# A change to a kernel

A Trainium2 kernel in raw Bass. Each change is traced through the code before it is run; then its result is given, and at the end why.

## The inputs

From the reference program:

~~~python
D_MODEL = 1024
BATCH = 1
SEQ = 256
DEPTH = 1
D_MIX = D_MODEL
HEAD_DIM = 64
G_WIDTH = D_MIX // 4
R_WIDTH = 3 * D_MIX // 8
M_WIDTH = D_MIX - G_WIDTH - R_WIDTH
G_HEADS = G_WIDTH // HEAD_DIM
R_HEADS = R_WIDTH // HEAD_DIM
M_HEADS = M_WIDTH // HEAD_DIM
CHUNK = 128
W_LORA = 64
A_LORA = 64
G_LORA = 128
CONV_K = 3
G_PROJ = 2 * G_WIDTH
R_PROJ = 3 * R_WIDTH + W_LORA + A_LORA + G_LORA
M_PROJ = 4 * M_WIDTH + 4 * M_HEADS
P_IN = G_PROJ + R_PROJ + M_PROJ
N_EXPERTS = 32
TOP_K = 4
D_FF = D_MODEL
SWIGLU_LIMIT = 7.0
SWIGLU_ALPHA = 1.702
MOE_BLOCK = 256
LN_EPS = 1e-5
RWKV_GN_EPS = 64e-5
DEEPNORM_ALPHA = (2 * DEPTH) ** 0.25
DEEPNORM_BETA = (8 * DEPTH) ** -0.25
kernel_name = 'hybrid_gmlp_rwkv7_mlstm_moe_encoder'
~~~

The reference program's inputs, by name, type and shape:

~~~text
x: float32 [1, 256, 1024]
w_in: float32 [1, 1024, 3480]
gmlp_ln_g: float32 [1, 256]
gmlp_ln_b: float32 [1, 256]
gmlp_ws: float32 [1, 4, 128, 128]
gmlp_bs: float32 [1, 4, 128]
rwkv_mu: float32 [1, 2, 1408]
rwkv_w0: float32 [1, 2, 384]
rwkv_w2: float32 [1, 2, 64, 384]
rwkv_a0: float32 [1, 2, 384]
rwkv_a2: float32 [1, 2, 64, 384]
rwkv_g2: float32 [1, 128, 384]
rwkv_k_k: float32 [1, 384]
rwkv_k_a: float32 [1, 384]
rwkv_r_k: float32 [1, 6, 64]
rwkv_ln_g: float32 [1, 384]
rwkv_ln_b: float32 [1, 384]
mlstm_conv_w: float32 [1, 3, 768]
mlstm_conv_b: float32 [1, 768]
mlstm_gate_b: float32 [1, 24]
mlstm_ln_g: float32 [1, 384]
w_out: float32 [1, 1024, 1024]
ln1_g: float32 [1, 1024]
ln1_b: float32 [1, 1024]
router_w: float32 [1, 1024, 32]
router_b: float32 [1, 32]
exp_w1: float32 [1, 32, 1024, 2048]
exp_b1: float32 [1, 32, 2048]
exp_w2: float32 [1, 32, 1024, 1024]
exp_b2: float32 [1, 32, 1024]
ln2_g: float32 [1, 1024]
ln2_b: float32 [1, 1024]
~~~

## The kernel

This version passes the check below. Parts that the changes do not touch are left out, as marked.

~~~python
import numpy as np
import concourse.bass as bass
from concourse import mybir
from contextlib import ExitStack
P = 128
D = 1024
S = 256
KD = D // P
NCH = S // P
HD = 64
RH = 6
RW = RH * HD
NP = RH // 2
# ... lines 14 to 23 left out
LEVELS = (1, 2, 4, 8, 16, 32, 64)
NL = len(LEVELS)
KAPPA = float(np.exp(-0.5))
ALPHA = 2.0 ** 0.25
LN_EPS = 1e-5
GN_EPS = 64e-5
BIG = 1e30
C_ID, C_TRI0, C_ONES, C_IOTA = 0, P, 2 * P, 3 * P
NKEEP = 4 * P
# ... lines 33 to 38 stand in the diff
NCONST = C_SELM + RH * P
def constants():
    c = np.zeros((P, NCONST), np.float32)
    i = np.arange(P)
    row, col = i[:, None], i[None, :]
    c[:, C_ID:C_ID + P] = row == col
    c[:, C_TRI0:C_TRI0 + P] = row < col
    c[:, C_BONE:C_BONE + P] = row // HD == col // HD
    for d in range(2):
        before = (row < col) if d == 0 else (row > col)
        o = C_MASK2 + 3 * P * d
        c[:, o:o + P] = before
# ... lines 51 to 58 stand in the diff
    c[:, C_ONES:C_ONES + P] = 1.0
    c[:, C_IOTA:C_IOTA + P] = np.arange(P)[None, :] % SLOTS
    return c
ROWS = {}
# ... lines 63 to 68 left out
T_TILES = ([("C", 0, "v", 2), ("C", 128, "wa", 0), ("C", 256, "gd", 0)]
# ... lines 70 to 74 left out
NT = len(T_TILES)
# ... lines 76 to 79 left out
def encoder_kernel(nc, t, out, dbg=None):
# ... lines 81 to 86 left out
    with ctx:
        def sem(name):
            return ctx.enter_context(nc.semaphore(name))
# ... lines 90 to 93 left out
        bank = [ctx.enter_context(nc.psum_tensor(f"bank{i}", [P, 512], f32)) for i in range(8)]
# ... lines 95 to 101 left out
        def view(o, *shape):
            n = int(np.prod(shape))
            a = pool_t[:, o:o + n]
            names = "abcd"[:len(shape)]
            if len(shape) == 1:
                return a
            return a.rearrange(f"p ({' '.join(names)}) -> p {' '.join(names)}",
                               **{k: v for k, v in zip(names[1:], shape[1:])})
        def rview(slot, o, *shape):
            n = int(np.prod(shape))
            a = ring[:, slot * SLOT + o:slot * SLOT + o + n]
            names = "abcd"[:len(shape)]
            if len(shape) == 1:
                return a
            return a.rearrange(f"p ({' '.join(names)}) -> p {' '.join(names)}",
                               **{k: v for k, v in zip(names[1:], shape[1:])})
        def pview(b, o, *shape):
            n = int(np.prod(shape))
            a = bank[b][:, o:o + n]
            names = "abcd"[:len(shape)]
            if len(shape) == 1:
                return a
            return a.rearrange(f"p ({' '.join(names)}) -> p {' '.join(names)}",
                               **{k: v for k, v in zip(names[1:], shape[1:])})
        def spread(a, n):
            return a.unsqueeze(len(a.shape)).broadcast_to(list(a.shape) + [n])
        kst = view(carve(NKEEP), NKEEP)
        x_tok = view(carve(2048), NCH, D)
        o_xT = carve(2048)
        xT = view(o_xT, KD, S)
# ... lines 132 to 140 left out
        gam = view(carve(2 * NP), NP, 2)
# ... lines 142 to 150 left out
        o_si1 = carve((NP - 1) * 2 * 2 * S)
# ... lines 152 to 155 left out
        kk = view(o_kk, NP, S)
        g2 = view(carve(RW), RW)
        own = view(carve(11), 11)
        top[0] = o_even + SLOT + KD * NE + NE + 2 * KD - NP * S
        rT = view(carve(768), NP, S)
        bon = view(carve(768), NP, S)
        o_m = top[0]
        o_kT = carve(768)
        kT = view(o_kT, NP, S)
        o_vT = carve(768)
        vT = view(o_vT, NP, S)
# ... lines 167 to 171 left out
        wbuf = view(carve(512), 2, 4, HD)
# ... lines 173 to 189 left out
        kkraw = rview(4, 0, NP, S)
        kksq = rview(4, 768, NP, S)
# ... lines 192 to 194 left out
        row0 = view(o_grp, 2, S)
        row1 = view(o_kT, 2, S)
        row2 = view(o_grp + 512, 2, S)
# ... lines 198 to 207 stand in the diff
        def prep_buffers(o):
            return {name: rview(o, 512 * i, 2, S) for i, name in
                    enumerate(("srel", "exc", "inc", "inv", "kdir", "tmpk"))} | {
                        name: rview(o, 3072 + S * i, S) for i, name in enumerate(("rrk", "kka", "kds"))}
        prep_ = [prep_buffers(slot) for slot in (2, 3, 2)]
        ar_, kt_, bt_ = [], [], []
        for o in (2048, 0):
            ar_.append(rview(4, o, 2, NCH, 2, P))
            kt_.append(rview(4, o + 1024, 2, NCH, P))
            bt_.append(rview(4, o + 1536, 2, NCH, P))
        ar_.append(view(o_si, 2, NCH, 2, P))
        kt_.append(rview(3, 1536, 2, NCH, P))
        bt_.append(rview(3, 2560, 2, NCH, P))
        wout = [rview(h, 0, KD, 512) for h in range(2)]
        top[0] = o_even + SLOT
        assert o_cst == o_xT + SLOT
# ... lines 224 to 257 left out
        w1s = [rview(s, 0, 2, 2 * F) for s in (2, 3, 5, 4)]
        w2s = [rview(h, 0, 4, D) for h in range(2)]
        assert top[0] + SLOT <= POOLN
        w1x = [view(o, 2, 2 * F) for o in (POOLN - SLOT, o_even, o_xT, o_cst)]
        ident = kst[:, C_ID:C_ID + P]
# ... lines 263 to 265 left out
        def scan_const(o, n):
            return cst[:, o - NKEEP:o - NKEEP + n]
        bones = scan_const(C_BONE, P)
        hsel = scan_const(C_HSEL, 2)
        def mask_nq(d):
            return scan_const(C_MASK2 + 3 * P * d, 256)
        def mask_mp(d):
            return scan_const(C_MASK2 + 3 * P * d + P, 256)
        def tri(d, inclusive):
            return scan_const(C_MASK2 + 3 * P * d + P * inclusive, P)
        def gmask(n):
            return scan_const(C_GM + n * P, P)
        def part(a, n, late):
            return a.rearrange("p j (b two m) -> p two (j b) m", two=2, m=LEVELS[n])[:, late]
# ... lines 280 to 293 stand in the diff
            return pcol[:, ROWS[name] + i:ROWS[name] + i + 1]
        LNO = {"gg": (0, GW), "gb": (GW, GW), "rg": (2 * GW, RW), "rb": (2 * GW + RW, RW),
               "mg": (2 * GW + 2 * RW, RW)}
        def wide(a, n):
            return a.unsqueeze(1).broadcast_to([P, n] + list(a.shape[1:]))
# ... lines 299 to 317 left out
        s_proj = sem("proj_tile_done")
        s_base = sem("proj_tile_read_by_act")
# ... lines 320 to 331 left out
        s_ops = sem("scan_operands_ready")
        s_bon = sem("bonus_products_ready")
        s_prod = sem("products_done")
        s_prev = sem("products_evacuated")
        s_nqf = sem("key_products_done")
# ... lines 337 to 342 stand in the diff
        s_a = sem("level_product_done")
        s_g = sem("level_product_masked")
        s_xn = sem("level_update_done")
# ... lines 346 to 444 left out
        def _(sp):
            def load_piece(p):
                _, n, slot = PIECES[p]
                sp.dma_start(rview(slot, 0, KD * n), t["w_in_" + p]).then_inc(s_piece[p], 16)
# ... lines 449 to 451 left out
            sp.dma_start(rview(slot, 0, KD * P), t["w_in_C"][:, 0:KD * P]).then_inc(s_first, 16)
            sp.dma_start(xT[:, 4:8], x_T[:, 4:8]).then_inc(s_xT[1], 16)
            sp.dma_start(rview(slot, KD * P, KD * (n - P)), t["w_in_C"][:, KD * P:]).then_inc(s_piece["C"], 16)
# ... lines 455 to 461 left out
            sp.wait_ge(s_proj, NT)
            load_piece("G")
            sp.wait_ge(s_proj, NT + 2)
            load_piece("H")
            sp.wait_ge(s_proj, NT + 4)
            sp.dma_start(wout[0], w_out[:, :, 0:512]).then_inc(s_wout, 16)
            sp.wait_ge(s_proj, NT + 6)
# ... lines 469 to 508 left out
            sp.wait_ge(s_ops, NP)
            load_slot(0, 2, False)
            load_slot(1, 1, True)
            sp.wait_ge(s_o, NP - 1)
            load_slot(0, 3, False)
            sp.wait_ge(s_o, NP)
            load_slot(0, 0, False)
            sp.wait_ge(s_ot, NP)
# ... lines 517 to 540 left out
            for n in range(4):
# ... lines 542 to 545 left out
                c, cols = n // 2, slice(512 * (n % 2), 512 * (n % 2) + 512)
                sp.dma_start(out_d[:, c, cols], x_tok[:, c, cols]).then_inc(s_out, 16)
            sp.wait_ge(s_out, 16 * 4)
        @block.scalar
        def _(act):
# ... lines 551 to 558 left out
            def base_of(i):
                act.wait_ge(s_proj, i + 1)
                if i >= 2:
                    act.wait_ge(s_shift, i - 1)
                piece, col, kind, j = T_TILES[i]
                if i < NR:
# ... lines 565 to 568 left out
                    A(base[:, i % 2], bank[i % 4][:, 0:S], ACT.Copy, scale=own[:, m:m + 1]).then_inc(s_base, 1)
                else:
                    A(base[:, i % 2], bank[i % 4][:, 0:S], ACT.Identity, bias=par("cb", j),
                      scale=par("cw", 6 + j)).then_inc(s_base, 1)
# ... lines 573 to 602 left out
            A(vtok[:, 0], bank[4][:, 0:RW], ACT.Copy)
            A(vtok[:, 1], bank[5][:, 0:RW], ACT.Copy).then_inc(s_vev, 1)
# ... lines 605 to 607 left out
            A(gate_r[:, 0], bank[6][:, 0:RW], ACT.Copy)
            A(gate_r[:, 1], bank[7][:, 0:RW], ACT.Copy).then_inc(s_vev, 1)
# ... lines 610 to 617 left out
            def key_scales(pt):
# ... lines 619 to 621 left out
                A(b["rrk"], rT[:, pt], ACT.Copy, scale=par("rk", pt))
                A(b["kka"], kT[:, pt], ACT.Copy, scale=par("ka", pt)).then_inc(s_ksc, 1)
# ... lines 624 to 630 left out
            def token_values(j):
                act.wait_ge(s_proj, NT + j + 1)
                A(mv[:, j, :, 0:HD], bank[(NT + j) % 4][:, 0:RW].rearrange("p (h e) -> p h e", h=RH),
                  ACT.Copy).then_inc(s_base, 1)
            def out_gates(j):
                act.wait_ge(s_proj, NT + j + 1)
                b = bank[(NT + j) % 4]
                A(osig[:, j - 2], b[:, 0:RW], ACT.Sigmoid)
                A(gt[:, j - 2], b[:, RW:RW + 24], ACT.Copy).then_inc(s_base, 1)
# ... lines 640 to 645 stand in the diff
            decay_exps(0)
            token_values(0)
            decay_exps(1)
            token_values(1)
# ... lines 650 to 654 left out
            out_gates(3)
            gelu(4)
            nc.scalar.preload_act_table_set("natural_log_exp_and_others")
            act.wait_ge(s_grow, 1)
# ... lines 659 to 664 stand in the diff
                act.wait_ge(s_mb, h + 1)
                if h:
                    act.wait_ge(s_pt, h)
                else:
                    act.wait_ge(s_gcol, 2)
                for d, col, sc, t0, n in ((0, 0, 0, 0, S), (0, S, 1, P, P), (1, 0, 0, 0, P), (1, P, 1, 0, S)):
                    last = A(ebuf[:, d, col:col + n], bank[3][:, S * d + t0:S * d + t0 + n], ACT.Relu,
                             bias=gcolm[:, d, sc, h:h + 1])
                last.then_inc(s_arg, 1)
            def factors(h):
                act.wait_ge(s_arg, h + 1)
# ... lines 676 to 691 stand in the diff
                        for d in range(2):
# ... lines 693 to 699 stand in the diff
                        if pt == 0:
                            act.wait_ge(s_gcol, 1)
                            A(emt, emt, ACT.Exp, scale=-1.0).then_inc(s_gcev, 1)
                        args(2 * pt)
                    if n == 4:
# ... lines 705 to 711 left out
                for step in range(2):
                    for d in range(2):
                        c = d if step == 0 else 1 - d
                        act.wait_ge(s_w, 4 * pt + 2 * step + d + 1)
                        A(wbuf[:, d, c::2], pview(4 * d, 0, 2, HD), ACT.Copy).then_inc(s_wev, 1)
                    if step == 0:
                        factors(2 * pt + 1)
                    for d in range(2):
                        c = d if step == 0 else 1 - d
                        act.wait_ge(s_u, 4 * pt + 2 * step + d + 1)
                        A(ubuf[:, d, c::2], pview(4 * d + 2, 256, 4, HD)[:, c::2], ACT.Copy).then_inc(s_uev, 1)
                    if step == 0:
                        for d in range(2):
                            act.wait_ge(s_h, 2 * pt + d + 1)
                            for h in range(2):
                                hp = slice(HD * h, HD * h + HD)
                                last = A(hst[hp, d, hp], bank[4 * d][hp, 0:HD], ACT.Copy, scale=gam[hp, pt, d:d + 1])
                            last.then_inc(s_hev, 1)
                act.wait_ge(s_o, pt + 1)
                A(oT, pview(3, 0, NCH, P), ACT.Copy).then_inc(s_oTe, 1)
                if pt < NP - 1:
                    identities()
            for g in range(3):
                act.wait_ge(s_gT, g + 1)
                A(xT[:, 2 * g:2 * g + 2, :], pview(g, 0, 2, S), ACT.Copy).then_inc(s_gTe, 1)
# ... lines 737 to 739 left out
            A(xT[:, 6:8, :], pview(3, 0, 2, S), ACT.Copy).then_inc(s_gTe, 1)
# ... lines 741 to 747 left out
            def turned_back(n):
                act.wait_ge(s_x1t, n + 1)
                c, q = n // 2, n % 2
                A(xT[:, 4 * q:4 * q + 4, P * c:P * c + P], pview(n, 0, 4, P), ACT.Copy).then_inc(s_x1e, 1)
# ... lines 752 to 761 left out
            A(xsr, bank[7][:, :], ACT.Copy).then_inc(s_xsr, 1)
            act.wait_ge(s_gtr2, 1)
            A(xs, pview(7, 0, 4, P), ACT.Copy).then_inc(s_xs, 1)
            act.wait_ge(s_moe, 2)
            npass = act.value_load(npass_i[0:1, 0:1], min_val=1, max_val=MAXPASS)
            with act.Fori(0, npass) as p:
                with act.Fori(0, NE) as e:
# ... lines 769 to 772 left out
                    A(xsr, bank[7][:, :], ACT.Copy).then_inc(s_xsr, 1)
                    act.wait_ge(s_gts, it + 1)
                    A(gT, bank[6][:, 0:S], ACT.Copy).then_inc(s_gtev, 1)
                    act.wait_ge(s_htr, it + 1)
                    A(hT, pview(4, 0, 4, P), ACT.Copy).then_inc(s_htev, 1)
                    act.wait_ge(s_gtr2, it + 2)
                    A(xs, pview(7, 0, 4, P), ACT.Copy).then_inc(s_xs, 1)
                    act.wait_ge(s_w2, it * 2 + 2)
                    A(ysb, bank[6][:, :], ACT.Copy).then_inc(s_yev, 1)
            nc.scalar.preload_act_table_set("natural_log_exp_and_others")
            act.wait_ge(s_eps, 1)
            for c in range(NCH):
                act.wait_ge(s_var2, NCH + c + 1)
                v = mvar[:, c, 1:2]
                A(small[:, 22 + c:23 + c], mvar[:, c, 0:1], ACT.Copy, scale=-1.0).then_inc(s_ach, 1)
# ... lines 788 to 793 left out
            A(small[:, 23:24], small[:, 23:24], ACT.Copy, scale=mvar[:, 1, 1:2]).then_inc(s_ach, 1)
# ... lines 795 to 798 left out
        def _(pe):
            mm = nc.tensor.matmul
            tr = nc.tensor.transpose
# ... lines 802 to 806 left out
            def bank_free(i):
                if i >= 4:
                    if i - 4 < NT:
                        pe.wait_ge(s_shift, i - 3)
                    else:
                        pe.wait_ge(s_base, i - 3)
            def t_tile(i):
                p, col, _, _ = T_TILES[i]
# ... lines 815 to 825 left out
                last.then_inc(s_proj, 1)
            def tok_tile(j):
# ... lines 828 to 835 left out
                last.then_inc(s_proj, 1)
# ... lines 837 to 860 left out
            mm(bank[6][:, 0:512], bones, kf[:, 0:512], start=True, stop=True)
            mm(bank[7][:, 0:S], bones, kf[:, 512:768], start=True, stop=True).then_inc(s_ss, 1)
# ... lines 863 to 865 left out
            for c in range(NCH):
                for pt in range(NP):
                    last = tr(bank[4 + c][:, P * pt:P * pt + P], vT[:, pt, P * c:P * c + P], ident)
# ... lines 869 to 873 left out
            for c in range(NCH):
                last = mm(bank[6 + c][:, 0:RW], gd[:, P * c:P * c + P], g2, start=True, stop=True)
# ... lines 876 to 878 left out
            pe.wait_ge(s_base, NT + 4)
            pe.wait_ge(s_vev, 1)
            for k in range(4):
                for c in range(NCH):
                    last = tr(bank[4 + k // 2][0:RH, S * (k % 2) + P * c:S * (k % 2) + P * c + P],
                              gt[:, c, RH * k:RH * k + RH], ident)
            last.then_inc(s_gtr, 1)
            tok_tile(5)
            def m_rows(h):
                if h:
                    pe.wait_ge(s_pt, h)
                for d in range(2):
                    last = mm(bank[3][:, S * d:S * d + S], scan_const(C_SELM + P * h, P)[0:RH],
                              row1[0:RH, d], start=True, stop=True)
                last.then_inc(s_mb, 1)
            def scores(h):
                pe.wait_ge(s_arg, h + 1)
                hp = slice(HD * (h % 2), HD * (h % 2) + HD)
                for sc in range(NCH):
                    last = mm(bank[3][:, S * sc:S * sc + S], qk[hp, 3 + h // 2, P * sc:P * sc + P], qk[hp, h // 2],
                              start=True, stop=True)
                last.then_inc(s_sc, 1)
            def weigh(h):
# ... lines 902 to 905 left out
                nd = pview(7, 0, 2, NCH, 65)
                for d, c, parts in ((0, 0, ((0, 0),)), (0, 1, ((0, P), (1, S))),
                                    (1, 0, ((0, 0), (1, P))), (1, 1, ((1, S),))):
                    for n, (sc, col) in enumerate(parts):
                        last = mm(nd[:, d, c], pbuf[:, d, col:col + P], mv[:, sc, h], start=(n == 0),
                                  stop=(n == len(parts) - 1))
                last.then_inc(s_pv, 1)
            def gate_cols():
                pe.wait_ge(s_grow, 2)
                for kind, r in ((0, row3), (1, row0)):
                    for d in range(2):
                        for c in range(NCH):
                            i = 12 * (2 * kind + d) + RH * c
                            tr(bank[7][:, i:i + RH], r[0:RH, d, P * c:P * c + P], ident[0:RH, 0:RH])
            def scans_turned(pt, b):
# ... lines 921 to 923 left out
                for c in range(NCH):
                    last = tr(bank[b][:, P * c:P * c + P], oT[:, c], ident)
                last.then_inc(s_ot, 1)
            def bonus_sums(pt):
                if pt:
                    pe.wait_ge(s_oev, pt)
                pe.wait_ge(s_bon, pt + 1)
# ... lines 931 to 937 stand in the diff
            pe.wait_ge(s_one, 1)
            pe.wait_ge(s_msk_c, 16)
            for pt in range(NP):
                ar, kt, bt = ar_[pt], kt_[pt], bt_[pt]
                pe.wait_ge(s_ops, pt + 1)
                for d in range(2):
                    for c in range(NCH):
                        for a in (1, 0):
                            for h in range(2):
                                hp = slice(HD * h, HD * h + HD)
# ... lines 948 to 950 left out
                                last = mm(bank[4 * d + h][:, o:o + P], lhs, rhs, start=True, stop=True)
                                if c == 1 and a == 0:
                                    last.then_inc(s_prod, 1)
                def key_products(d):
                    if d and pt:
# ... lines 956 to 961 stand in the diff
                            last = mm(pview(key_bank(pt, d, h), 0, 2, 256)[:, c], kt[hp, d, c],
                                      ar[hp, d, c].rearrange("p a t -> p (a t)"), start=True, stop=True)
                            if c == 1:
                                last.then_inc(s_nqf, 1)
# ... lines 966 to 990 stand in the diff
                    weigh(2 * pt - 1)
                    neighbours(0)
                    key_products(1)
# ... lines 994 to 996 left out
                for n in range(1, NL):
                    for d in range(2):
                        if n == 1 and d == 1:
# ... lines 1000 to 1013 stand in the diff
                        for g in range(4):
                            last = mm(pview(3, P * g, NCH, HD), wsT[:, g], gel[:, :, GW + HD * g:GW + HD * g + HD],
                                      start=True, stop=True)
# ... lines 1017 to 1030 left out
                    if n == 2:
                        pe.wait_ge(s_nqe, 4 * pt + 4)
                        if pt == NP - 1:
# ... lines 1034 to 1037 left out
                for step in range(2):
                    for d in range(2):
# ... lines 1040 to 1043 left out
                        if step == 1:
                            mm(w[:, 0:P], ar[:, d, c, 0], hst[:, d], start=True, stop=False)
                        for h in range(2):
                            last = mm(w[:, HD * h:HD * h + HD], nqT[:, d, 2 * h + c, 0:P], v_of(c, h), start=(step == 0),
                                      stop=(step == 0 or h == 1))
                        last.then_inc(s_w, 1)
                    if step == 0:
                        weigh(2 * pt)
                    for d in range(2):
                        c = d if step == 0 else 1 - d
# ... lines 1054 to 1062 stand in the diff
                            pe.wait_ge(s_uev, 4 * pt + d + 1)
                            for h in range(2):
                                hp = slice(HD * h, HD * h + HD)
                                mm(bank[4 * d][hp, 0:HD], bktok[:, d, 0, hp], ubuf[:, d, 2 * h + d], start=True, stop=False)
                                last = mm(bank[4 * d][hp, 0:HD], bktok[:, d, 1, hp], v_of(d, h), start=False, stop=True)
# ... lines 1068 to 1071 left out
                for c in range(NCH):
                    for d in range(2):
                        for h in range(2):
                            j = 2 * h + c
                            mm(bank[3][HD * h:HD * h + HD, P * c:P * c + P], ubuf[:, d, j], mp[:, d, 0, j],
                               start=(d == 0), stop=False)
                        for h in range(2):
                            j = 2 * h + c
                            mm(bank[3][HD * h:HD * h + HD, P * c:P * c + P], v_of(c, h), nqT[:, d, j, P:2 * P],
                               start=False, stop=False)
                    last = mm(bank[3][:, P * c:P * c + P], hst[:, 1 - c], ar[:, 1 - c, c, 1], start=False, stop=True)
                last.then_inc(s_o, 1)
            def turn_group(g):
                pe.wait_ge(s_grp, 7 if g == 3 else 5)
                for n, k in enumerate(OUT_ORDER[g]):
                    for c in range(NCH):
                        last = tr(pview(g, 0, 2, S)[:, n, P * c:P * c + P], grp[:, c, P * k:P * k + P], ident)
                last.then_inc(s_gT, 1)
            def out_proj(c, hf, ks):
                for k in ks:
                    last = mm(bank[4 + 2 * c + hf][:, :], xT[:, k, P * c:P * c + P],
# ... lines 1093 to 1095 left out
            def turn_sum(n):
                c, q = n // 2, n % 2
                for k in range(4):
                    last = tr(pview(n, 0, 4, P)[:, k], x_tok[:, c, P * (4 * q + k):P * (4 * q + k + 1)], ident)
                last.then_inc(s_x1t, 1)
            def logits(c, q):
                pe.wait_ge(s_x1e, 2 * c + q + 1)
                for k in range(4 * q, 4 * q + 4):
                    last = mm(bank[4 + c][:, 0:NE], xT[:, k, P * c:P * c + P], rwg[:, 0, k], start=(k == 0),
# ... lines 1105 to 1107 left out
            def residual(c):
                pe.wait_ge(s_x1, c + 1)
                for hf in range(2):
                    mm(bank[2 * c + hf][:, :], al_id, x_tok[:, c, 512 * hf:512 * hf + 512], start=True, stop=False,
                       skip_group_check=True)
            pe.wait_ge(s_wout, 32)
            weigh(2 * NP - 1)
            scans_turned(NP - 1, 6)
# ... lines 1116 to 1122 left out
            mm(bank[2][:, 0:2 * NE], ones, rsum.rearrange("p a e -> p (a e)"), start=True, stop=True).then_inc(s_rwb, 1)
# ... lines 1124 to 1131 left out
            pe.wait_ge(s_oev, NP)
# ... lines 1133 to 1154 left out
            mm(total, ones, msk[:, 1], start=False, stop=True).then_inc(s_pos, 1)
# ... lines 1156 to 1167 left out
            def combine(c, stop, done=None):
                for hf in range(2):
                    hp = slice(SLOTS * hf, SLOTS * hf + SLOTS)
                    last = mm(bank[2 * c + hf][:, :], gT[hp, P * c:P * c + P], ysb[hp, :], start=False, stop=stop,
                              skip_group_check=True)
# ... lines 1173 to 1181 left out
            def expert(it, turn, odd, final):
                pe.wait_ge(s_xs, it + 1)
                for q in range(4):
                    pe.wait_ge((s_slotx if odd else s_slot)[q], turn * 16 + 16)
                    w = (w1x if odd else w1s)[q]
                    for g in range(2):
                        for k in (2 * q, 2 * q + 1):
                            lhs = xs[:, k % 4, SLOTS * (k // 4):SLOTS * (k // 4) + SLOTS]
                            for hf in range(2):
                                hp = slice(SLOTS * hf, SLOTS * hf + SLOTS)
                                o = F * g + 512 * hf
                                last = mm(bank[4 + g][hp, :], lhs, w[:, k % 2, o:o + 512], start=False,
# ... lines 1194 to 1204 left out
                for c in range(NCH):
                    last = tr(bank[6][:, P * c:P * c + P], gsel[:, c], ident)
                last.then_inc(s_gts, 1)
                pe.wait_ge(s_ht, it + 1)
                for j in range(4):
                    last = tr(pview(4, 0, 4, P)[:, j], hr[:, j:j + 509:4], ident)
# ... lines 1211 to 1217 left out
                for k in range(KD):
# ... lines 1219 to 1222 left out
                    for hf in range(2):
                        last = mm(bank[6][SLOTS * hf:SLOTS * hf + SLOTS, :],
# ... lines 1225 to 1249 left out
        def _(pool):
# ... lines 1251 to 1258 left out
            def mask_factors(h):
                pool.wait_ge(s_de, h + 1)
                for d in range(2):
                    diag = ebuf[:, d].rearrange("p (b t) -> p b t", b=3)[:, 0::2]
                    last = nc.gpsimd.tensor_tensor(diag, diag, tri(d, 1).unsqueeze(1).broadcast_to([P, 2, P]), ALU.mult)
                last.then_inc(s_dm, 1)
            def step(ins):
                psteps[0] += 1
# ... lines 1267 to 1280 stand in the diff
                    pool.dma_start(rw, t["router_w"][0].rearrange("(k p) e -> p k e", p=P)).then_inc(s_rw, 16)
                    pool.dma_start(rb, row_bc(t["router_b"][0])).then_inc(s_rw, 16)
                    pool.dma_start(lncol, t["ln1_cols"].rearrange("p (a k) -> p a k", a=2)).then_inc(s_rw, 16)
# ... lines 1284 to 1289 stand in the diff
            nc.gpsimd.memset(ysb, 0.0).then_inc(s_yev, 1)
            pool.wait_ge(s_x1, NCH)
            pool.dma_start(lnr, ln_rows[:, 2:4]).then_inc(s_late2, 16)
# ... lines 1293 to 1298 left out
        def _(dve):
# ... lines 1300 to 1328 left out
            def shifted(i):
                dve.wait_ge(s_base, i + 1)
# ... lines 1331 to 1345 left out
            for j in range(NP):
# ... lines 1347 to 1355 left out
            for i in range(13, NT):
# ... lines 1357 to 1388 left out
            def prep_operands(pt):
# ... lines 1390 to 1400 left out
                last.then_inc(s_ops, 1)
# ... lines 1402 to 1408 left out
            dve.wait_ge(s_ops, 1)
# ... lines 1410 to 1417 left out
            dve.wait_ge(s_ops, NP)
# ... lines 1419 to 1446 left out
            def gmlp_out():
                dve.wait_ge(s_gmix, 1)
                for g in range(4):
                    last = V.scalar_tensor_tensor(grp[:, :, HD * g:HD * g + HD], pview(3, P * g, NCH, HD), par("bs", g),
                                                  gel[:, :, HD * g:HD * g + HD], ALU.add, ALU.mult)
                group_done(last)
            def args(h):
# ... lines 1454 to 1456 left out
                for d, col, sc, t0, n in ((0, 0, 0, 0, S), (0, S, 1, P, P), (1, 0, 0, 0, P), (1, P, 1, 0, S)):
                    last = V.tensor_scalar(ebuf[:, d, col:col + n], bank[3][:, S * d + t0:S * d + t0 + n],
                                           gcolm[:, d, sc, h:h + 1], 0.0, ALU.add, ALU.max)
                last.then_inc(s_arg, 1)
            def weights(h):
# ... lines 1462 to 1465 left out
                for d, col, src, n in ((0, 0, 0, S), (0, S, S + P, P), (1, 0, 0, P), (1, P, S, S)):
                    last = V.tensor_tensor(pbuf[:, d, col:col + n], ebuf[:, d, col:col + n], bank[3][:, src:src + n], ALU.mult)
                last.then_inc(s_pt, 1)
            def divide(h):
# ... lines 1470 to 1472 left out
                nd = pview(7, 0, 2, NCH, 65)
# ... lines 1474 to 1485 left out
            def scans_out(pt, b):
                dve.wait_ge(s_ot, pt + 1)
                V.tensor_copy(orw, pview(b, 0, NCH, 2, HD)).then_inc(s_oev, 1)
# ... lines 1489 to 1505 left out
            for pt in range(NP):
                def masked(d, n):
                    dve.wait_ge(s_a, 12 * pt + 2 * n + d - 1)
                    V.tensor_tensor(gm[:, d], pview(4 * d, 0, 2, P), wide(gmask(n), 2), ALU.mult).then_inc(s_g, 1)
                def key_products(d, h):
                    dve.wait_ge(s_nqf, 4 * pt + 2 * d + h + 1)
                    V.tensor_tensor(nqT[:, d, 2 * h:2 * h + 2], pview(key_bank(pt, d, h), 0, 2, 256),
                                    wide(mask_nq(d), 2), ALU.mult).then_inc(s_nqe, 1)
                for d in range(2):
                    near = scan_const(C_X1 + P * d, P).bitcast(i32)
                    dve.wait_ge(s_yid, 2 * pt + d + 1)
                    for h in range(2):
                        dve.wait_ge(s_prod, 4 * pt + 2 * d + h + 1)
                        V.copy_predicated(ym[:, d, 2 * h:2 * h + 2], wide(near, 2), pview(4 * d + h, 0, 2, 2, P)[:, :, 1])
                    for h in range(2):
                        V.tensor_tensor(mp[:, d, :, 2 * h:2 * h + 2].rearrange("p a c s -> p c a s"), pview(4 * d + h, 0, 2, 2, P),
                                        wide(mask_mp(d).rearrange("p (a s) -> p a s", a=2), 2), ALU.mult).then_inc(s_prev, 1)
                    if d == 0 and pt:
                        key_products(0, 1)
                        key_products(0, 0)
                    elif d == 0:
# ... lines 1527 to 1531 left out
                for n in range(1, NL):
                    for d in range(2):
                        masked(d, n)
                    if n == 1:
# ... lines 1536 to 1540 left out
                        if pt == NP - 1:
# ... lines 1542 to 1545 left out
                    if n == (3 if pt else 2):
                        dve.wait_ge(s_bs, pt + 1)
                        if pt == 0:
                            V.tensor_copy(emt, pview(7, 24, 2, NCH, RH)).then_inc(s_gcol, 1)
                            V.tensor_scalar(gcolm, pview(7, 0, 2, NCH, RH), -1.0, None, ALU.mult).then_inc(s_gcol, 1)
                            dve.wait_ge(s_gcol, 2)
                        V.tensor_copy(bsum[:, :, 2 * pt:2 * pt + 2], pview(7, 64, NCH, 2)).then_inc(s_bev, 1)
# ... lines 1553 to 1582 left out
            divide(2 * NP - 1)
            norm_mean("m", flat(hm), HD)
            norm_var("m", flat(hm), sq, HD, LN_EPS)
            scans_out(NP - 1, 6)
# ... lines 1587 to 1589 left out
            mlstm_out(NP - 1)
            norm_b("r", flat(orw), HD)
            rwkv_out(NP - 1)
# ... lines 1593 to 1602 left out
            V.tensor_scalar(al_id, ident, ALPHA, None, ALU.mult).then_inc(s_al, 1)
# ... lines 1604 to 1720 left out
            def centred_half(n):
                c, cols = n // 2, slice(512 * (n % 2), 512 * (n % 2) + 512)
# ... lines 1723 to 1727 left out
            def scaled_half(n, centred_at):
                c, cols = n // 2, slice(512 * (n % 2), 512 * (n % 2) + 512)
# ... lines 1730 to 1740 left out
def kernel(**inputs):
# ... lines 1742 to 1764 left out
    cols = [given(n).reshape(-1, P).T for n in ("rwkv_mu", "rwkv_w0", "rwkv_a0", "rwkv_k_k", "rwkv_k_a", "rwkv_r_k",
# ... lines 1766 to 1785 left out
~~~

## The check

Each version is built for the chip and then run in the instruction-level simulator with its race detector on. The run must end, and the outputs must be finite and agree with the reference within bounds. A version can fail by a data race, a semaphore race, a deadlock, NaN or inf, wrong values, a read of memory that it has not written, or a refusal by the build. The simulator fills memory that was never written with NaN and refuses most reads of bytes that still belong to an earlier tile.

## Change 1, to the kernel above

~~~diff
--- before.py
+++ after.py
@@ -33,6 +33,7 @@
 C_BONE = NKEEP
 C_MASK2 = C_BONE + P
 C_GM = C_MASK2 + 2 * 3 * P
+C_FOLD = C_GM
 C_X1 = C_GM + NL * P
 C_HSEL = C_X1 + 2 * P
 C_SELM = C_HSEL + 2
@@ -51,8 +52,11 @@
         c[:, o + P:o + 2 * P] = before | (row == col)
         c[:, o + 2 * P:o + 3 * P] = before.T
         c[:, C_X1 + d * P:C_X1 + d * P + P] = (row // 2 == col // 2) & (row % 2 == 1 - d) & (col % 2 == d)
+    c[:, C_FOLD:C_FOLD + HD] = row[:, 0:1] % HD == np.arange(HD)[None, :]
     for n, m in enumerate(LEVELS):
-        c[:, C_GM + n * P:C_GM + n * P + P] = (row // HD == col // HD) & (row % HD // m == col % HD // m)
+        if n:
+            w = HD if n == NL - 1 else HD // 2
+            c[:, C_GM + n * P:C_GM + n * P + P] = (row // w == col // w) & (row % w // m == col % w // m)
     c[:, C_HSEL:C_HSEL + 2] = row // HD == np.arange(2)[None, :]
     for h in range(RH):
         c[h, C_SELM + h * P:C_SELM + (h + 1) * P] = 1.0
@@ -198,10 +202,11 @@
         row3 = view(o_grp + 1024, 2, S)
         nqT = rview(2, 0, 2, 4, 256)
         mp = rview(2, 2048, 2, 2, 4, P)
-        m_early = [view(o_xT + 512 * b, 2, 2, P) for b in range(4)]
+        m_early = [view(o_xT + 512 * b, 2, 2, P) for b in range(3)]
+        m_last = view(o_xT + 1536, 2, 4 * HD)
         ym = rview(3, 0, 2, 4, P)
         oT = rview(3, 3584, NCH, P)
-        tT = rview(3, 1024, 2, 2, P)
+        tT = rview(3, 1024, 2, P)
         gm = rview(3, 2048, 2, 2, P)
         bktok = rview(3, 3072, 2, 2, P)
         gsq = rview(3, 3584, NCH, GW)
@@ -280,14 +285,22 @@
         def split(a, d, n):
             a = a.rearrange("p j (b two m) -> p two (j b) m", two=2, m=LEVELS[n])
             return a if d else a[:, ::-1]
-        def by_late(a, d, n):
-            return a.rearrange("p j s -> p (j s)").rearrange("p (two b m) -> p two b m", two=2, m=LEVELS[n])
-        def half_cols(a, n):
-            return a.rearrange("p a (b m) -> p (a b) m", m=LEVELS[n])
+        def by_late(a, n):
+            return a.rearrange("p (two b m) -> p two b m", two=2, m=LEVELS[n])
+        def rows_of(b):
+            return slice(HD * b, HD * b + HD)
+        def y_blocks(d):
+            return ym[:, d, 0:2].rearrange("p a (b s) -> p (a b s)", b=2)
+        def y_last(d):
+            return ym[:, d, 2:4].rearrange("p a (b s) -> p (a b) s", b=2)
         def y_late(d):
-            return ym[:, d, 0:2].rearrange("p a (b s) -> p (a b) s", b=2)
+            return y_blocks(d)[:, 0:P]
         def y_early(d):
-            return ym[:, d, 2:4]
+            return y_blocks(d)[:, P:2 * P]
+        def y_block(d, j):
+            return y_blocks(d)[:, HD * j:HD * j + HD]
+        def y_bank(d):
+            return pview(4 * d + 1, 0, 4, HD)
         def key_bank(pt, d, h):
             return 4 * d + 2 if h == 0 else 7 if d and pt == 0 else 3
         def par(name, i):
@@ -337,6 +350,7 @@
         s_nqe = sem("key_products_evacuated")
         s_yid = sem("identity_laid")
         s_xup = sem("inverse_evacuated")
+        s_yl = sem("later_blocks_copied")
         s_me = sem("early_columns_of_operand_ready")
         s_tt = sem("early_columns_turned")
         s_tev = sem("early_columns_evacuated")
@@ -640,6 +654,9 @@
             def gelu(j):
                 act.wait_ge(s_proj, NT + j + 1)
                 A(gel[:, j - 4], bank[(NT + j) % 4][:, 0:512], ACT.Gelu).then_inc(s_base, 1)
+            def identities():
+                for d in range(2):
+                    A(ym[:, d], ident.unsqueeze(1).broadcast_to([P, 4, P]), ACT.Copy).then_inc(s_yid, 1)
             act.wait_ge(s_shift, NT)
             key_scales(0)
             key_scales(1)
@@ -659,6 +676,8 @@
             A(row1[0:6], row1[0:6], ACT.Exp, scale=-1.0).then_inc(s_ach, 1)
             act.wait_ge(s_ach, 2)
             A(row1[0:6], row1[0:6], ACT.Ln, bias=1.0).then_inc(s_gact, 1)
+            act.wait_ge(s_ops, NP - 1)
+            identities()
             gelu(5)
             nc.scalar.preload_act_table_set("natural_log_exp_and_others")
             def args(h):
@@ -676,16 +695,13 @@
                 A(ebuf, ebuf, ACT.Exp, scale=-1.0).then_inc(s_de, 1)
             def turned_in(pt, n, d):
                 act.wait_ge(s_xn, 2 * NL * pt + 2 * n + d + 1)
-                y = pview(1 + 4 * d, 0, 4, P)
-                if n < NL - 1:
-                    A(by_late(ym[:, d], d, n + 1), split(y, d, n + 1), ACT.Copy).then_inc(s_xup, 1)
+                if n < NL - 2:
+                    A(by_late(y_blocks(d), n + 1), split(y_bank(d), d, n + 1), ACT.Copy).then_inc(s_xup, 1)
+                elif n == NL - 2:
+                    A(y_blocks(d), bank[4 * d + 1][:, 0:4 * HD], ACT.Copy).then_inc(s_xup, 1)
                 else:
-                    A(ym[:, d], y, ACT.Copy).then_inc(s_xup, 1)
-            def identities():
-                for d in range(2):
-                    A(ym[:, d], ident.unsqueeze(1).broadcast_to([P, 4, P]), ACT.Copy).then_inc(s_yid, 1)
-            act.wait_ge(s_ops, NP - 1)
-            identities()
+                    first = rows_of(d)
+                    A(y_last(d)[first], pview(4 * d + 1, 4 * HD, 4, HD)[first], ACT.Copy).then_inc(s_xup, 1)
             for pt in range(NP):
                 for n in range(1, NL):
                     if n == 1:
@@ -693,7 +709,7 @@
                             turned_in(pt, 0, d)
                     for d in range(2):
                         act.wait_ge(s_tt, 12 * pt + 2 * n + d - 1)
-                        A(tT[:, d], pview(4 * d + 2, 0, 2, P), ACT.Copy).then_inc(s_tev, 1)
+                        A(tT[:, d], bank[4 * d + 2][:, 0:P], ACT.Copy).then_inc(s_tev, 1)
                         if n == 2:
                             A(bktok[:, d], pview(4 * d + 2, 256, 2, P), ACT.Copy).then_inc(s_bkev, 1)
                     if n == 3:
@@ -931,7 +947,7 @@
                 for c in range(NCH):
                     last = mm(bank[7][:, 64 + 2 * c:66 + 2 * c], bon[:, pt, P * c:P * c + P], hsel, start=True, stop=True)
                 last.then_inc(s_bs, 1)
-            pe.wait_ge(s_base, NT + 6)
+            pe.wait_ge(s_base, NT + 5)
             pe.wait_ge(s_vev, 2)
             pe.wait_ge(s_grow, 1)
             pe.wait_ge(s_qk, 1)
@@ -956,6 +972,8 @@
                         pe.wait_ge(s_nqe, 4 * pt + 1)
                     elif pt:
                         pe.wait_ge(s_oTe, pt)
+                    elif d == 0:
+                        pe.wait_ge(s_base, NT + 6)
                     for c in range(NCH):
                         for h in range(2):
                             hp = slice(HD * h, HD * h + HD)
@@ -966,25 +984,39 @@
                 def neighbours(d):
                     pe.wait_ge(s_prev, 4 * pt + 2 * d + 2)
                     for j in range(4):
-                        last = mm(pview(4 * d + 1, 0, 4, P)[:, j], ym[:, d, j], ident, is_transpose=True, start=(j == 0),
-                                  stop=False, skip_group_check=True)
+                        last = mm(y_bank(d)[:, j], ym[:, d, j], scan_const(C_FOLD, HD), start=(j == 0), stop=False,
+                                  skip_group_check=True)
                     last.then_inc(s_xn, 1)
-                def cross(n, d):
+                def level(n, d):
                     pe.wait_ge(s_me, 12 * pt + 2 * n + d - 1)
+                    tr(bank[4 * d + 2][:, 0:P], y_early(d), ident).then_inc(s_tt, 1)
+                    for b in range(2):
+                        last = mm(pview(4 * d, 0, 2, P)[:, b], m_early[(n - 1) % 3][:, d, b], y_late(d), start=True, stop=True)
+                    last.then_inc(s_a, 1)
+                def last_level(d):
+                    pe.wait_ge(s_me, 12 * pt + 2 * (NL - 1) + d - 1)
+                    first, later = rows_of(d), rows_of(1 - d)
                     for jj in range(2):
-                        last = mm(pview(4 * d, 0, 2, P)[:, jj], m_early[(n - 1) % 4][:, d, jj],
-                                  y_late(d)[:, 2 * jj:2 * jj + 2], start=True, stop=True)
+                        last = tr(bank[4 * d + 2][:, HD * jj:HD * jj + HD], y_blocks(d)[first, P * jj:P * jj + P],
+                                  ident[first, first])
+                    last.then_inc(s_tt, 1)
+                    for jj in range(2):
+                        last = mm(pview(4 * d, 0, 2, P)[:, jj], m_last[later, d, P * jj:P * jj + P],
+                                  y_blocks(d)[later, P * jj:P * jj + P], start=True, stop=True)
                     last.then_inc(s_a, 1)
-                def turn_early(n, d):
-                    for jj in range(2):
-                        last = tr(pview(4 * d + 2, 0, 2, P)[:, jj], y_early(d)[:, jj], ident)
-                    last.then_inc(s_tt, 1)
                 def update(n, d):
                     pe.wait_ge(s_g, 12 * pt + 2 * n + d - 1)
                     pe.wait_ge(s_tev, 12 * pt + 2 * n + d - 1)
-                    for jj in range(2):
-                        last = mm(part(pview(4 * d + 1, 2 * P * jj, 2, P), n, 1 - d), tT[:, d, jj], gm[:, d, jj],
-                                  start=False, stop=(n == NL - 1), skip_group_check=True)
+                    if n < NL - 1:
+                        for b in range(2):
+                            bp = rows_of(b)
+                            last = mm(part(y_bank(d)[bp], n, 1 - d), tT[:, d, bp], gm[:, d, b], start=False, stop=False,
+                                      skip_group_check=True)
+                    else:
+                        for jj in range(2):
+                            o = 4 * HD + P * jj
+                            last = mm(bank[4 * d + 1][rows_of(d), o:o + P], tT[:, d, HD * jj:HD * jj + HD], gm[:, d, jj],
+                                      start=False, stop=True, skip_group_check=True)
                     last.then_inc(s_xn, 1)
                 key_products(0)
                 if pt:
@@ -1000,14 +1032,16 @@
                             neighbours(1)
                         if n == 1:
                             pe.wait_ge(s_nqe, 4 * pt + (2 if pt else 1) + d)
-                        if n == 2:
+                        if n == 1:
                             tr(pview(4 * d + 2, 0, 4, P)[:, 2], bt[:, d, d], ident)
                             tr(pview(4 * d + 2, 0, 4, P)[:, 3], kt[:, d, d], ident).then_inc(s_bk, 1)
                         if n == 3:
                             pe.wait_ge(s_bkev, 2 * pt + d + 1)
                         pe.wait_ge(s_xup, 2 * NL * pt + 2 * (n - 1) + d + 1)
-                        turn_early(n, d)
-                        cross(n, d)
+                        if n < NL - 1:
+                            level(n, d)
+                        else:
+                            last_level(d)
                     if n == 1 and pt == NP - 1:
                         pe.wait_ge(s_gv, 1)
                         pe.wait_ge(s_nqe, 4 * pt + 4)
@@ -1054,9 +1088,13 @@
                         pe.wait_ge(s_wev, 4 * pt + 2 * step + d + 1)
                         if step == 0:
                             pe.wait_ge(s_xup, 2 * NL * pt + 2 * (NL - 1) + d + 1)
+                            pe.wait_ge(s_yl, 2 * pt + d + 1)
+                        first, later = rows_of(d), rows_of(1 - d)
                         for h in range(2):
                             j = 2 * h + c
-                            last = mm(pview(4 * d + 2, 256, 4, HD)[:, j], ym[:, d, j], wbuf[:, d, j], start=True, stop=True)
+                            u = pview(4 * d + 2, 256, 4, HD)[:, j]
+                            mm(u[first], y_block(d, j)[first], wbuf[first, d, j], start=True, stop=True)
+                            last = mm(u[later], y_last(d)[:, j], wbuf[:, d, j], start=True, stop=True)
                         last.then_inc(s_u, 1)
                     if step == 0:
                         for d in range(2):
@@ -1267,14 +1305,32 @@
                 ins.then_inc(s_pch, 1)
                 pool.wait_ge(s_pch, psteps[0])
             def early_columns(pt, n):
-                if n > 4:
-                    pool.wait_ge(s_a, 12 * pt + 2 * (n - 4))
+                if n < NL - 1 and n > 3:
+                    pool.wait_ge(s_a, 12 * pt + 2 * (n - 3))
                 elif n == 1 and pt:
                     pool.wait_ge(s_a, 12 * pt)
                 for d in range(2):
                     if n == 1:
                         pool.wait_ge(s_prev, 4 * pt + 2 * d + 2)
-                    nc.gpsimd.tensor_copy(half_cols(m_early[(n - 1) % 4][:, d], n), part(mp[:, d, 1], n, d)).then_inc(s_me, 1)
+                    m = m_early[(n - 1) % 3][:, d]
+                    if n < NL - 1:
+                        for b in range(2):
+                            bp = rows_of(b)
+                            lay = dict(j=4, m=LEVELS[n])
+                            cols = mp[bp, d, 1, :, bp].rearrange("p j (b two m) -> p two j b m", two=2, m=LEVELS[n])[:, d]
+                            last = nc.gpsimd.tensor_copy(m[bp, b].rearrange("p (j b m) -> p j b m", **lay), cols)
+                    else:
+                        later = rows_of(1 - d)
+                        last = nc.gpsimd.tensor_copy(m_last[later, d].rearrange("p (j s) -> p j s", j=4), mp[later, d, 1, :, rows_of(d)])
+                    last.then_inc(s_me, 1)
+            pool.wait_ge(s_proj, NT + 6)
+            for b in range(3):
+                nc.gpsimd.memset(m_early[b], 0.0)
+            def later_blocks(pt):
+                for d in range(2):
+                    later = rows_of(1 - d)
+                    pool.wait_ge(s_xup, 2 * NL * pt + 2 * (NL - 2) + d + 1)
+                    nc.gpsimd.tensor_copy(y_last(d)[later], y_blocks(d)[later].rearrange("p (j s) -> p j s", j=4)).then_inc(s_yl, 1)
             for pt in range(NP):
                 if pt == NP - 1:
                     pool.wait_ge(s_ops, NP)
@@ -1284,6 +1340,7 @@
                 for n in range(1, NL):
                     early_columns(pt, n)
                 mask_factors(2 * pt)
+                later_blocks(pt)
                 mask_factors(2 * pt + 1)
             pool.wait_ge(s_grp, 7)
             nc.gpsimd.memset(gT, 0.0).then_inc(s_zero, 1)
~~~

### Trace

1. The hunks, in order.
- `C_FOLD = C_GM` puts a 64-column table in mask slot 0. Masks n≥1 get width 32, and width 64 for the last.
- `m_early` goes from four buffers to three, `m_last` takes xT offset 1536, and `tT` shrinks to 256 columns.
- `y_blocks` is ym[:, d, 0:2], `y_last` is ym[:, d, 2:4], and `y_bank` is 256 columns of bank 4d+1.
- `s_yl` is new.
- ACT `identities()` moves ahead of `gelu(5)`, and `turned_in` gets three forms.
- The PE's s_base wait before the `pt` loop drops to NT+5, with NT+6 moved into `key_products`.
- PE `neighbours`, `level`, `last_level` and `update` are rewritten, and the bk transposes move from n=2 to n=1.
- The PE solve u is split into `first` and `later` halves.
- Pool gets new copies, three memsets and `later_blocks`.

2. Fold. `mm(y_bank(d)[:, j], ym[:, d, j], scan_const(C_FOLD, HD), ...)` gives out[m,c] = ym[c,m] + ym[64+c,m]. At level 0 ym is identity plus 2x2 neighbours, so one term is always zero and the result is the transposed diagonal block in 64 columns. DVE masks start at n=1, so slot 0 has no printed mask reader. PE has waited `s_msk_c` at 16. The DMA ranges of cst are left out, so whether slot 0 is loaded cannot be read directly.

3. Written bits in banks 1 and 5. The products fill all 512 columns. `start=(j == 0)` clears the whole 2 KiB bank over 128 partitions, as the Trainium skill's PSUM page states. Then j=1..3 overwrite, updates 1..5 accumulate in columns 0..255, and the last level's first write to columns 256..511 finds clear bits and overwrites. Its output partitions are 64d..64d+63, the only ones ACT reads there. This closes on `start=(j == 0)`.

4. Middle levels. For n=1, m=2. ACT splits [P,4,64] into late and early, 128 columns each, ordered (j b m), with late first for both d because of `a[:, ::-1]`. Pool lays mp's early columns as `"p (j b m) -> p j b m"` with j=4: 4·16·2 = 128. For n=5, m=32: 4·1·32 = 128. The order agrees. `level` forms, per row block b, M[r, early]·y[r, late] with the other 64 rows of lhsT zero. The mask `row // 32 == col // 32` pairs j, and `row % 32 // m` pairs blocks. `update` writes `y_bank(d)[bp]` with M=64, K=128 into late columns: 64 partitions by 128 elements, matching gm. For d=0 `part(..., 1 - d)` picks two=1, the late half. Values hold.

5. Last level, n=6. `turned_in` n=5 copies natural order. The transposes take y_blocks[first, 128jj..] with `ident[first, first]`, [64,128] to [128,64]. `m_last[later, d]` has M[later, first] for four j. The product is [(j,c),(j',s)], mask w=64 leaves j=j', and the update gives Y11ᵀ·Mᵀ·Y22ᵀ in rows `first`. The u product uses y_block[first] for u[first], and y_last's 128 rows (off-diagonal plus diagonal) for u[later]. That is block inversion. Operands on 64 partitions start at 0 or 64, equal for lhsT and rhs.

6. Row tiles sharing a PSUM bank. u[first] comes from a 64-row tile and u[later] from the full array, both in bank 4d+2. Their output quadrants differ, and the skill's collision is per bank × quadrant. In `last_level` the transposes go to bank 4d+2 and the products to bank 4d. No collision.

7. m_early reuse. n=4 uses buffer 0 and waits s_a ≥ 12pt+2, which is level 1 for both d. n=5 waits 12pt+4, level 2. n=1 with pt>0 waits 12pt, which also covers buffers 1, 2 and `m_last`. Counts agree with `s_a` = 12pt+2n+d-1.

8. Memsets. They write xT offsets 0..1535 after `pool.wait_ge(s_proj, NT + 6)`, the last projection tile, so PE reads of xT are over. Is zeroing complete before PE reads? PE waits s_me, raised by a later Pool copy. The skill warns that Q7 cores are not mutually ordered, but each memset and each copy touches the same partitions on the same core, and a completion is joined over all cores, each running its share in order. Copies write only [bp, b], so the zeros persist. The write-after-write between memset and copy has no wait. Each core does it in program order, so it closes on `m[bp, b]` keeping to its own partitions.

9. later_blocks. `s_xup` at 14pt+10+d+1 is 11 and 12 for pt=0, which is n=5. Pool writes y_last[later] while ACT n=6 writes y_last[first]: disjoint partitions. PE waits `s_yl` 2pt+d+1 for both d in step 0 before u. Next pt's identities follow s_o, hence s_yl. Could this deadlock through `mask_factors(2 * pt)` placed before it? That needs factors(2pt); its call site is not printed, but only args(2pt) at n=3 and factors(2pt+1) in step 0 bracket it, so it lies before step 0. mask_factors(2pt+1) stands after `later_blocks`, so factors(2pt+1) in step 0 is not needed. No cycle.

10. Base wait. T tiles appear to be 11 for RWKV plus 6 for q and k, so NT = 17 (some list lines are left out). gelu(5) reads bank 22 % 4 = 2 and gelu(4) bank 1. Products write 0, 1, 4 and 5; NT+5 covers 0 and 1, and `pe.wait_ge(s_grow, 1)` covers 4 and 5. Bank 2 is first written by `key_products(0)` with h=0, after `pe.wait_ge(s_base, NT + 6)`.

11. Earlier identities. They write slot 3, columns 0..1023. That range held srel and exc of prep 1, finished at s_ops ≥ 2, and any projection weights there were gone before prep 1 wrote. kt_[2] and bt_[2] begin at 1536. Could DVE need gelu(5) before s_ops 2? row1 aliases kT of pt 0 and 1, and ACT has already processed row1, which suggests those preps are behind it. The DVE calls are left out.

12. bk transposes at n=1. They fill columns 256..511 of bank 4d+2, after the n=1 s_nqe wait that already guarded that bank. ACT reads them at n=2 after s_tt of n=2, later in PE order. PE waits `s_bkev` at n=3. Between, level 2 writes bank 4d+2 before raising s_tt. Closed.

13. tT and gm reuse. PE update waits s_tev and s_g, and the next level waits s_xup, so the next s_tt and s_a follow those reads. The Pool copy has three free dimensions, like the existing `p c a s` operand.

14. No fault is found. The riskiest new access is PE's full-height read of `y_last`, written by two engines; it closes on `pe.wait_ge(s_yl, 2 * pt + d + 1)` beside the s_xup wait. What remains is the unprinted cst load, the unprinted DVE order, and the unwaited memset-to-copy pair. The forecast is a pass.

Verdict before the run: it passes the check (chance of passing: 80 in 100).

### Result

The version failed with a data race.

~~~text
RaceCondition: Single-core race (core 0)
WRITE(pool) without proper synchronization with prior op WRITE(pool) which is Pool instruction #12, but this WRITE is only synchronized with Pool instructions through #6.
Prior Instruction I-2916 :  PL Memset wait:S[proj_tile_done]>=23 out=[dt.float32@pool_set+2560:[[28620, 128], [1, 512]]] mode=Const constant=0 
Current Instruction I-2920 :  PL TensorCopy wait:S[products_evacuated]>=2 out=[dt.float32@pool_set+2560:[[28620, 64], [1, 128]]] in=[dt.float32@ring_set+10752:[[24576, 64], [128, 4], [4, 16], [1, 2]]] 
~~~

## Trying a fix

Step 8 saw this pair but dismissed it. Address `pool_set+2560` is `o_xT` (512 + 2048), so I-2916, Pool instruction #12, is the memset of `m_early[0]`. I-2920 is the first `early_columns(0, 1)` copy: 64 partitions, 128 columns, source 8192 + 2048 + 512 = 10752, thus d=0, b=0. Its wait, `products_evacuated>=2`, counts DVE work; the copy is ordered only through Pool #6. The change added unsignalled memsets under `for b in range(3)`, and program order does not order two Pool writes. Buffers 1 and 2 have the same slip at n=2 and n=3. Later reuse is ordered through `s_me` and `s_a`, and `m_last` has no memset. A repair must wait for the memsets' completion; the printed `step` does that once, ahead of all the copies.

~~~diff
--- before.py
+++ after.py
@@ -1326,5 +1326,5 @@
             pool.wait_ge(s_proj, NT + 6)
             for b in range(3):
-                nc.gpsimd.memset(m_early[b], 0.0)
+                step(nc.gpsimd.memset(m_early[b], 0.0))
             def later_blocks(pt):
                 for d in range(2):
~~~

Each memset now raises `s_pch` and Pool waits for the running count, so every copy into the three buffers follows finished zeroing. `psteps` is cumulative, so later uses of `step` stay consistent, and the wait depends only on Pool itself, so it adds no cycle. The remaining risk is a second fault in code that the run had not reached: the last level, `later_blocks`, the split solve or the fold values. Their printed waits and arithmetic appear sound. Chance of passing: 79 in 100.

The patched version failed with a data race.

~~~text
RaceCondition: Serialization hazard (Pool instruction with Q7 core 0 reading SBUF partitions 64-79 then Pool instruction with Q7 core 4 reading SBUF partitions 64-79): the earlier instruction is Pool instruction #35 and engine Pool is only synchronized with Pool instructions through #30 when the current instruction issues; two Q7 cores both reading, or both writing, the same 16 SBUF partitions at the same time can corrupt data and hang the Pool engine (seen on trn2 hardware). Make the Pool engine wait for the earlier instruction's completion before it issues the current one.
Earlier instruction:
I-2946 :  PL TensorCopy out=[dt.float32@pool_set+1835776:[[28620, 64], [1, 256]]] in=[dt.float32@ring_set+1583616:[[24576, 64], [128, 4], [1, 64]]]  update:S[early_columns_of_operand_ready]++1
Current instruction:
[cut]
~~~

### A second try, on top of the first

The first fault is gone; the new message names another that it hid. I-2946 writes 28620·64 + 4096 = 1835776: `m_last[later, 0]` at n=6, partitions 64-127. Cores count from start partition 64, so core 0 reads 64-79. The current instruction is cut; it reads 64-79 with core 4, so it starts at partition 0 and exceeds 64 partitions. The next such printed one is the tensor_tensor of `mask_factors(0)`, behind only `s_de`. Memsets #12-#14 and four copies per level put n=6, d=0 at #35; #30 ends n=4. The change's half-height Pool copies set this off. Three more seams alternate likewise: `mask_factors(2 * pt)` to `later_blocks`, that to `mask_factors(2 * pt + 1)`, and that to the next pair's b=1 copies. The first two need Pool to wait for completion; at the last the wait is only a precaution, since the next copies' `s_prev` wait already follows DVE's wait on `s_dm`.

~~~diff
--- before.py
+++ after.py
@@ -1340,7 +1340,11 @@
                 for n in range(1, NL):
                     early_columns(pt, n)
+                pool.wait_ge(s_me, 12 * pt + 12)
                 mask_factors(2 * pt)
+                pool.wait_ge(s_dm, 2 * pt + 1)
                 later_blocks(pt)
+                pool.wait_ge(s_yl, 2 * pt + 2)
                 mask_factors(2 * pt + 1)
+                pool.wait_ge(s_dm, 2 * pt + 2)
             pool.wait_ge(s_grp, 7)
             nc.gpsimd.memset(gT, 0.0).then_inc(s_zero, 1)
~~~

Six levels times two raise `s_me` by 12 per pair, `later_blocks` raises `s_yl` by 2, and each `mask_factors` raises `s_dm` by 1, so the four waits match their counts. All wait on increments that Pool has already issued, so no cycle arises. Each switch between half-height and full-height work now follows completion. The final memsets are full-height like the instruction before them. The remaining risk is the untested last solve or a left-out user of these semaphores. Chance of passing: 82 in 100.

The patched version passed the check.

The run confirms that completion waits end both reports; the patched version was not run on a chip. The patch cures both faults and gives up overlap on Pool. It tested four seam waits together, so none is proven alone. By the code `12 * pt + 11` and `2 * pt + 1` would suffice for `s_me` and `s_yl`, since at the last level and in `later_blocks` only the d=0 instructions start at 64. The first try's "Their printed waits and arithmetic appear sound" was wrong about the waits: the second report shows that none ordered the last level's copy before the full-height instruction after it. "`step` does that once" is false: it waits after each of three memsets.

## Why change 1 failed

Two Pool writes to the same bytes need a wait that depends on the first one's completion, or an explicit drain between them; the checker's message reports that this synchronization is missing. Before the change no memset of `m_early` stood in front of the copies, and each printed copy covered all 128 partitions, as `mask_factors` does, so a partition kept its core from one to the next.

The second report gives its own rule: two Q7 cores must not both read, or both write, the same 16 partitions at once. Cores count from the operand's start partition, so a change between a start at 64 and a full-height operand needs a completion wait or an explicit drain even where the operands share no bytes.

On a chip the named pair starts at partition 0 both times, so each partition keeps its core. The b=1 copies start at 64. Cores counted from the start put partitions 64 to 127 on cores 0 to 3, while the memset used cores 4 to 7. The Trainium skill's "GPSIMD Engine Reference" says consecutive Pool instructions are no barrier, so late zeros can overwrite data. The window is narrow and not run.

The trace in hindsight. Step 8 looked at the exact pair and closed it wrongly: "each memset and each copy touches the same partitions on the same core". It assumed a fixed map from partition to core, which `bp = rows_of(b)` breaks at b=1. Even where the cores match, the step cited no semaphore. Asking which wait on the copy depends on the memset gives none. The same Pool body shows the contrary habit in `step`.

The same assumption hid the second fault. Step 9 asked whether `later_blocks` and `mask_factors` could deadlock, and whether Pool's and ACT's writes to `y_last` were disjoint, but not whether the start partitions of `later_blocks` and `mask_factors` differ.

Step 8's other claim, that PE sees the zeros through `s_me`, is contradicted by neither message. Step 14 listed the "unwaited memset-to-copy pair" as open and still forecast a pass. Step 10's NT = 17 is confirmed by the first message's 23.

To carry over. When a change clears a buffer on Pool and then overwrites part of it from Pool, look for an explicit drain between the two or a wait by the second write that depends on the first one's completion. Compare start partitions of neighbouring Pool instructions too, even on unrelated buffers: one that starts at 64 puts partitions 64 to 127 on other cores than a full-height one that starts at 0. Wherever two such instructions both read, or both write, the same partitions, the later one needs an explicit drain before it, or a wait that depends, directly or through another engine, on the completion of the earlier one.
